# A change to a kernel

A Trainium2 kernel in raw Bass. Each change is traced through the code before it is run; then its result is given, and at the end why.

## The inputs

From the reference program:

~~~python
D_MODEL = 1024
BATCH = 1
SEQ = 1024
DEPTH = 2
DEC_BATCH = 1
DEC_SEQ = 64
PAST_LEN = 256
CHUNK = 64
HEAD_DIM = 64
ROPE_THETA = 10000.0
LN_EPS = 1e-5
D_FF = 4 * D_MODEL
A_WIDTH = D_MODEL // 2
A_GROUPS = 8
A_GROUP_DIM = A_WIDTH // A_GROUPS
A_CHUNK = 128
B_HEADS = (D_MODEL // 2) // HEAD_DIM
B_KV_HEADS = 2
B_GROUP = B_HEADS // B_KV_HEADS
B_WINDOW = 128
B_WIN_CHUNKS = B_WINDOW // CHUNK
C_HEADS = D_MODEL // HEAD_DIM
C_KV_HEADS = 4
C_GROUP = C_HEADS // C_KV_HEADS
IDX_HEADS = 4
IDX_DIM = 64
TOPK_MAX = 256
ATTN_QBLOCK = 128
N_EVEN = (DEPTH + 1) // 2
N_ODD = DEPTH // 2
ALPHA = (2.0 * DEPTH) ** 0.25
BETA = (8.0 * DEPTH) ** -0.25
B_Q = B_HEADS * HEAD_DIM
B_KV = B_KV_HEADS * HEAD_DIM
AB_IN = 2 * A_WIDTH + B_Q + 2 * B_KV
AB_OUT = A_WIDTH + B_Q
AB_SPLITS = (A_WIDTH, 2 * A_WIDTH, 2 * A_WIDTH + B_Q, 2 * A_WIDTH + B_Q + B_KV)
C_Q = C_HEADS * HEAD_DIM
C_KV = C_KV_HEADS * HEAD_DIM
C_QI = IDX_HEADS * IDX_DIM
C_OUT = C_Q
_drawn_inputs = setup_inputs
def setup_inputs(seed: int = 0) -> dict:
    key = jax.random.key(seed)
    ks = jax.random.split(key, 24)
    nrm = lambda k, shape, scale: jax.random.normal(k, shape, jnp.float32) * scale
    b_cache = min(B_WINDOW, PAST_LEN)
    return {
        "x_prompt": nrm(ks[0], (BATCH, SEQ, D_MODEL), 1.0),
        "x_sample": nrm(ks[1], (DEC_BATCH, DEC_SEQ, D_MODEL), 1.0),
        "cache_b_k": nrm(ks[2], (N_EVEN, DEC_BATCH, b_cache, B_KV_HEADS, HEAD_DIM), 1.0),
        "cache_b_v": nrm(ks[3], (N_EVEN, DEC_BATCH, b_cache, B_KV_HEADS, HEAD_DIM), 1.0),
        "cache_c_k": nrm(ks[4], (N_ODD, DEC_BATCH, PAST_LEN, C_KV_HEADS, HEAD_DIM), 1.0),
        "cache_c_v": nrm(ks[5], (N_ODD, DEC_BATCH, PAST_LEN, C_KV_HEADS, HEAD_DIM), 1.0),
        "cache_c_idx": nrm(ks[6], (N_ODD, DEC_BATCH, PAST_LEN, IDX_DIM), 1.0),
        "ab_w_in": nrm(ks[7], (N_EVEN, D_MODEL, AB_IN), D_MODEL ** -0.5),
        "a_ln_g": 1.0 + nrm(ks[8], (N_EVEN, A_WIDTH), 0.01),
        "a_ln_b": nrm(ks[9], (N_EVEN, A_WIDTH), 0.01),
        "a_ws": nrm(ks[10], (N_EVEN, A_GROUPS, A_CHUNK, A_CHUNK), A_CHUNK ** -0.5),
        "a_bs": 1.0 + nrm(ks[11], (N_EVEN, A_GROUPS, A_CHUNK), 0.01),
        "b_sinks": nrm(ks[12], (N_EVEN, B_HEADS), 0.5),
        "ab_w_out": nrm(ks[13], (N_EVEN, AB_OUT, D_MODEL), BETA * AB_OUT ** -0.5),
        "c_w_in": nrm(ks[14], (N_ODD, D_MODEL, C_IN), D_MODEL ** -0.5),
        "c_w_out": nrm(ks[15], (N_ODD, C_OUT, D_MODEL), BETA * C_OUT ** -0.5),
        "ln1_g": 1.0 + nrm(ks[16], (DEPTH, D_MODEL), 0.01),
        "ln1_b": nrm(ks[17], (DEPTH, D_MODEL), 0.01),
        "ln2_g": 1.0 + nrm(ks[18], (DEPTH, D_MODEL), 0.01),
        "ln2_b": nrm(ks[19], (DEPTH, D_MODEL), 0.01),
        "ff_w1": nrm(ks[20], (DEPTH, D_MODEL, D_FF), D_MODEL ** -0.5),
        "ff_w2": nrm(ks[21], (DEPTH, D_FF, D_MODEL), BETA * D_FF ** -0.5),
    }
def setup_inputs(seed=0):
    import zlib
    import numpy as np
    out = dict(_drawn_inputs(seed))
    spreads = {}
    factors = {'a_ln_g': 5.936,
     'a_ln_b': 5.743,
     'a_bs': 8.0,
     'b_sinks': 8.0,
     'ln1_g': 3.422,
     'ln1_b': 3.203,
     'ln2_g': 3.463,
     'ln2_b': 3.395,
     'cache_c_v': 2.927}
    for name, (base, spread) in spreads.items():
        noise = np.random.default_rng([zlib.crc32(name.encode()), seed]).standard_normal(out[name].shape)
        drawn = base * np.exp(spread * noise) if base else spread * noise
        out[name] = __import__('jax').numpy.asarray(drawn.astype(out[name].dtype))
    for name, factor in factors.items():
        out[name] = (out[name] * factor).astype(out[name].dtype)
    return out
~~~

## The kernel

This version passes the check below. Parts that the changes do not touch are left out, as marked.

~~~python
from contextlib import ExitStack
import numpy as np
import concourse.bass as bass
from concourse import mybir
ALU = mybir.AluOpType
ACT = mybir.ActivationFunctionType
F32 = mybir.dt.float32
F32R = mybir.dt.float32r
I32 = mybir.dt.int32
P = 128
D = 1024
KT = D // P
SEQ = 1024
DEC = 64
TOK = SEQ + DEC
NP_TILES = SEQ // P
NT = NP_TILES + 1
SAMPLE = NP_TILES
CHUNK = 64
HD = 64
HALF = HD // 2
D_FF = 4 * D
DEPTH = 2
ALPHA = (2.0 * DEPTH) ** 0.25
# ... lines 25 to 27 left out
A_WIDTH = D // 2
A_GROUPS = 8
A_GD = A_WIDTH // A_GROUPS
# ... lines 31 to 37 left out
C_Q = C_HEADS * HD
C_KVW = C_KV * HD
# ... lines 40 to 43 left out
COLS = 512
QUARTER = KT // 4
W_SLOTS = 5
FC = 256
N_FC = D_FF // FC
FT = FC // P
# ... lines 50 to 54 left out
IDX_COL = C_Q + 2 * C_KVW
IDX_W = C_QI + HD + IDX_HEADS
# ... lines 57 to 60 left out
OWN = NT + 1
# ... lines 62 to 69 left out
RING = 4
SCORED_EARLY = 3
BISECTED = [1, 2]
STEPS = 32
IDX_WIDTH = [max(nkeys(t) for t in C_RANKED[n::RING]) for n in range(RING)]
rows_of_slot = lambda sl: DEC if sl == OWN else P
KEY_QUADS = [range(s0, min(s0 + 4, KEY_SLOTS)) for s0 in range(0, KEY_SLOTS, 4)]
def tok(t):
    return t * P, t * P + rows(t)
RANGES = [(0, 384), (384, 768), (768, TOK)]
class Room:
    def __init__(self, nc, tag, at, end=None):
        self.nc, self.tag, self.at, self.end = nc, tag, at, end or nc.sbuf_usable_end
    def take(self, name, shape, dtype=F32):
        size = 4 * int(np.prod(shape[1:]))
        x = self.nc.alloc_sbuf_tensor_at(self.tag + name, shape, dtype, offset=self.at)
        self.at += -(-size // 32) * 32
        assert self.at <= self.end, (self.tag, name, self.at - self.end)
        return x
    def from_here(self, tag):
        return Room(self.nc, tag, self.at, self.end)
def encoder(nc, aps):
    with ExitStack() as ctx:
        base = Room(nc, "", -(-nc.sbuf_base // 64) * 64)
        act_at = base.at
        A = base.take("act", [P, NT, D])
        ident = base.take("ident", [P, P])
        ident_r = base.take("ident_r", [P, P], F32R)
        mhalf = base.take("minus_half", [P, 1])
        ps = ctx.enter_context(nc.psum_tensor("psum", [P, 8, COLS], F32))
        x2_stored, y_stored = [ctx.enter_context(nc.semaphore(n)) for n in ("x2_stored", "y_stored")]
        x2_dram = nc.dram_tensor("x2_scratch", (TOK, D), F32, kind="Internal").ap()
        aps = dict(aps, x2=x2_dram)
        keep_b = base.from_here("b_")
        va = keep_b.take("va", [P, NT, A_WIDTH])
        kb = keep_b.take("k", [P, NT + 1, P])
        vb = keep_b.take("v", [P, NT + 1, P])
        keep_c = base.from_here("c_")
        kc = keep_c.take("k", [P, NT + 2, C_KVW])
        vc = keep_c.take("v", [P, NT + 2, C_KVW])
        ki = keep_c.take("k_idx", [P, NT + 2, 2 * HD])
# ... lines 111 to 118 stand in the diff
        idx = {n: top.take(f"idx_scores{n}", [P, IDX_WIDTH[n]]) for n in [RING - 1, *range(RING - 1)]}
        top8 = top.take("top8", [P, RING, 8])
        bits = top.take("threshold_bits", [P, len(BISECTED)], I32)
        w1_at = (split.end - 2 * 4 * KT * FC) // 32 * 32
        piece = 4 * QUARTER * COLS
        early_c = EarlyPieces(nc, ctx, "c_in_", [base.at + n * 4 * QUARTER * IDX_W for n in range(3)],
# ... lines 125 to 140 stand in the diff
        self.pieces = [nc.alloc_sbuf_tensor_at(tag + f"w_early{n}", [P, QUARTER, width], F32, offset=at)
                       for n, at in enumerate(places)]
        self.w, self.columns = w.rearrange("(k p) n -> p k n", p=P), slice(c0, c0 + width)
    def load(self, eng, n):
        eng.dma_start(self.pieces[n][:], self.w[:, QUARTER * n:QUARTER * (n + 1), self.columns]).then_inc(self.arrived, 16)
class Stream:
    def __init__(self, nc, c, tag, room, w, chunks, done, early=(), early_arrived=None):
        self.early, self.early_arrived = early, early_arrived
        self.n_early = len(early)
        self.w = w.rearrange("(k p) n -> p k n", p=P)
        self.chunks = chunks
        self.n = 4 * len(chunks)
        self.raw = room.take("w_raw", [P, 2, QUARTER, COLS], F32)
        self.hi = room.take("w_hi", [P, W_SLOTS, QUARTER, COLS], F32R)
        self.lo = room.take("w_lo", [P, W_SLOTS, QUARTER, COLS], F32R)
        self.arrived = [c(nc.semaphore(tag + f"w_arrived{i}")) for i in range(2)]
        self.hi_made = c(nc.semaphore(tag + "w_hi_made"))
        self.lo_made = c(nc.semaphore(tag + "w_lo_made"))
        self.used = c(nc.semaphore(tag + "w_used"))
        self.done = done
# ... lines 161 to 172 left out
    def split_hi(self, act, n):
# ... lines 174 to 178 left out
        if n >= W_SLOTS:
# ... lines 180 to 182 left out
            else:
                act.wait_ge(self.done, NT * (j + 1))
        act.copy(self.hi[:, n % W_SLOTS, :, 0:w], self.raw_piece(n)).then_inc(self.hi_made, 1)
    def split_lo(self, dve, n):
        w = self.chunks[n // 4][1]
        dve.wait_ge(self.hi_made, n + 1)
        dve.tensor_tensor(self.lo[:, n % W_SLOTS, :, 0:w], self.raw_piece(n),
# ... lines 190 to 196 stand in the diff
            n = 4 * j + q
            if t == 0:
                pe.wait_ge(self.lo_made, n + 1)
            s = n % W_SLOTS
# ... lines 201 to 212 stand in the diff
        self.pool_tiles = NT - tail
        self.g = room.take(f"{name}_g", [P, width], F32)
        self.b = room.take(f"{name}_b", [P, width], F32)
        self.stats = room.take(f"{name}_stats", [P, 2, 6 * (width // COLS)], F32)
        self.mv = room.take(f"{name}_mv", [P, NT, 2], F32)
        self.var = room.take(f"{name}_var", [P, NT], F32)
        self.rstd = room.take(f"{name}_rstd", [P, NT], F32)
        self.shift = room.take(f"{name}_shift", [P, NT], F32)
        s = lambda what: c(nc.semaphore(tag + f"{name}_{what}"))
        self.loaded, self.chain, self.var_ready, self.rstd_ready = s("loaded"), s("chain"), s("var_ready"), s("rstd_ready")
        self.shift_ready, self.normalised, self.scaled, self.done = s("shift_ready"), s("normalised"), s("scaled"), s("done")
        self.tail_done = s("tail_done")
        self.links = 0
# ... lines 226 to 228 left out
    def link(self, dve, ins):
# ... lines 230 to 233 left out
        r, st = rows(t), self.stats[:, t % 2]
# ... lines 235 to 257 left out
    def offset(self, pool, x, t):
# ... lines 259 to 261 left out
        pool.wait_ge(self.scaled, t + 1)
        pool.tensor_tensor(x[0:r], x[0:r], self.b[0:r], ALU.add).then_inc(self.done if t < self.pool_tiles else self.tail_done, 1)
    def wait_done(self, eng, t):
        if t < self.pool_tiles:
            eng.wait_ge(self.done, t + 1)
        else:
            eng.wait_ge(self.tail_done, t - self.pool_tiles + 1)
def rope(dve, link, src, table, tmp, heads):
    r = src.shape[0]
    both = lambda c0, w: table[:, c0:c0 + w].unsqueeze(1).to_broadcast([r, heads, w])
# ... lines 272 to 278 stand in the diff
        c = s.enter_context
        chunks = [(0, COLS), (COLS, COLS), (2 * COLS, COLS), (3 * COLS, 2 * P)]
# ... lines 281 to 289 stand in the diff
        x_lo = c(nc.semaphore(tag + "x_lo_made"))
        evac_act = c(nc.semaphore(tag + "banks_read_by_scalar"))
        evac_dve = c(nc.semaphore(tag + "banks_read_by_vector"))
        chain = c(nc.semaphore(tag + "vector_chain"))
        consts = c(nc.semaphore(tag + "constants"))
        ident_copied = c(nc.semaphore(tag + "ident_copied"))
        ready = c(nc.semaphore(tag + "outputs_ready"))
# ... lines 297 to 328 left out
        def _(act):
            act.wait_ge(consts, 3)
            act.copy(ident_r[:], ident[:]).then_inc(ident_copied, 1)
# ... lines 332 to 338 stand in the diff
            x_high(1)
            for j in range(len(chunks)):
                for t in range(NT):
# ... lines 342 to 345 left out
                    if t == NT - 1:
                        for n in st.next_pieces(j):
# ... lines 348 to 356 stand in the diff
                    ln.normalise(act, va[:, NT - 1], NT - 1)
        @block.vector
        def _(dve):
            links = [0]
            def link(ins):
                links[0] += 1
                ins.then_inc(chain, 1)
                dve.wait_ge(chain, links[0])
# ... lines 365 to 371 stand in the diff
                st.split_lo(dve, n)
            for t in range(1, NT):
# ... lines 374 to 379 stand in the diff
                    turn = tmp[0:r, g % 2]
# ... lines 381 to 386 stand in the diff
                        if t >= 1:
                            ln.scale(dve, va[:, t - 1], t - 1)
                    if j == 2:
# ... lines 390 to 397 stand in the diff
                    if j == 3:
# ... lines 399 to 409 stand in the diff
        def _(pe):
            for j in range(len(chunks)):
                for t in range(NT):
                    g = j * NT + t
                    if j == 0:
                        pe.wait_ge(x_lo, t + 1)
                    before = g - 8
                    if before >= 0:
                        if before < 2 * NT:
# ... lines 419 to 425 stand in the diff
    tag = "ab_mix_"
    banks = [ps[:, i] for i in range(8)]
    with ExitStack() as s:
        c = s.enter_context
        sb = lambda name, shape: room.take(name, shape)
        sem = lambda name: c(nc.semaphore(tag + name))
# ... lines 432 to 438 left out
        S = sb("scores", [P, B_HEADS, 2 * P])
        E = sb("probs", [P, B_HEADS, 2 * P])
# ... lines 441 to 447 left out
        loaded, cache_arrived, stored = sem("loaded"), sem("cached_keys_arrived"), sem("outputs_stored")
# ... lines 449 to 531 left out
        def _(dve):
# ... lines 533 to 541 left out
            def gate(n):
# ... lines 543 to 547 left out
                else:
                    for g in range(A_GROUPS):
                        u = A[0:DEC, SAMPLE, g * A_GD:(g + 1) * A_GD]
                        ins = dve.scalar_tensor_tensor(out=u, in0=banks[n % 2 + 2][0:DEC, g * A_GD:(g + 1) * A_GD],
# ... lines 552 to 589 left out
        def _(pe):
# ... lines 591 to 645 left out
            def values(t):
# ... lines 647 to 649 left out
                for h in range(B_HEADS):
# ... lines 651 to 653 left out
                    for b in range(nb):
                        w = kwidth(t, b)
                        mm = pe.matmul(banks[6][0:r, h * HD:(h + 1) * HD], pT[0:w, h, b, 0:r],
                                       vb[0:w, first_slot(t) + b, kv * HD:(kv + 1) * HD], start=(b == 0), stop=(b == nb - 1))
                mm.then_inc(o_done, 1)
# ... lines 659 to 661 left out
            for t in range(NT):
                if t + 1 < NT:
                    scores(t + 1)
                p_transpose(t)
                if t + 2 < NT:
# ... lines 667 to 674 stand in the diff
        t, h = divmod(n, 2)
        r = rows(t)
        for b in range(4):
            c0 = (4 * h + b) * P
            mm = pe.transpose(self.bank_of(n)[:, b * P:b * P + r], self.A[0:r, t, c0:c0 + P], self.ident[0:r, 0:r])
# ... lines 680 to 687 stand in the diff
        act.wait_ge(self.turned, n + 1)
        act.copy(self.view(self.hi, n), self.bank(n)).then_inc(self.hi_made, 1)
# ... lines 690 to 696 stand in the diff
    G1 = FT * NR
    G2 = 2 * NT
    PAIRS = (N_FC - 4) // 2
    LAST = N_FC - 1
    LAG = 2
    RESID = 4
    tag = f"layer{layer}_"
    banks = [ps[:, i] for i in range(8)]
# ... lines 705 to 715 left out
    SHIFT = (4 - number[TAIL[0][0]]) % 8
    bank_number = lambda group: (number[group] + SHIFT) % 8
    emptied = lambda bank: max(k for k, group in enumerate(GROUPS) if bank_number(group) == bank) + 1
    with ExitStack() as s:
        c = s.enter_context
        sb = lambda name, shape, dt=F32: room.take(name, shape, dt)
        sem = lambda name: c(nc.semaphore(tag + name))
        chunks = [(0, COLS), (COLS, COLS)]
        done = sem("products_done")
        h_room = w_room.from_here(tag)
        st = Stream(nc, c, tag, w_room, w_out, chunks, done, early.pieces, early.arrived)
        w1_at = (w_room.end - 2 * 4 * KT * FC) // 32 * 32
# ... lines 728 to 747 stand in the diff
        h_done, relu_done, square_done = sem("h_product_done"), sem("relu_done"), sem("square_done")
# ... lines 749 to 755 stand in the diff
            if wait:
                sp.wait_ge(w1_lo_made, FT * i)
            sp.dma_start(w1_raw[:], w1[:, :, bass.ds(i, 1)].rearrange("p k n f -> p k (n f)")).then_inc(w1_in, 16)
        def load_w2(sp, i, wait):
            if wait:
                sp.wait_ge(w2_lo_made, i)
            sp.dma_start(w2_raw[:], w2[:, bass.ds(i, 1)].rearrange("p n f d -> p (n f) d")).then_inc(w2_in, 16)
        @block.sync
        def _(sp):
# ... lines 765 to 785 left out
            sp.wait_ge(freed, number[("out", 1, NT - 1)] + 1)
            ln2.load(sp)
            with sp.Fori(1, N_FC) as i:
# ... lines 789 to 794 stand in the diff
                a, b = tok(t)
                ln2.wait_done(sp, t)
                if layer == 0:
                    dst = aps["x2"][a:b]
                else:
                    dst = aps["y_prompt"][a:b] if t < SAMPLE else aps["y_sample"]
                sp.dma_start(dst, A[0:b - a, t]).then_inc(stored, 16)
            if layer == 1:
                sp.wait_ge(stored, 16 * NT)
# ... lines 804 to 907 left out
        def w2_low(dve, i):
            dve.wait_ge(w2_hi_made, i + 1)
            dve.tensor_tensor(w2_lo[:], w2_raw[:], w2_hi[:], ALU.subtract).then_inc(w2_lo_made, 1)
# ... lines 911 to 923 left out
        def add_y(dve, i, g):
# ... lines 925 to 930 left out
            if t == SAMPLE:
                dve.tensor_tensor(acc, banks[4 + g % 4][DEC:2 * DEC], acc, ALU.add).then_inc(y_low_read, 1)
                dve.wait_ge(y_low_read, 2 * i + j + 1)
            dve.tensor_tensor(acc, banks[4 + g % 4][0:r], acc, ALU.add).then_inc(y_read, 1)
        @block.vector
        def _(dve):
            def empty(kind, n):
                turns[kind].low(dve, n, freed)
            def add_resid(j, t):
                g, r = j * NT + t, rows(t)
                if t == NT - 1:
                    for n in st.next_pieces(j):
# ... lines 943 to 950 stand in the diff
                    if group in (("mix", 1), ("mix", 3)):
                        for n in EARLY_PIECES[group[1] // 2]:
# ... lines 953 to 960 stand in the diff
                        ln1.scale(dve, A[:, t - 1], t - 1)
                    add_resid(j, t)
                    if j == 1:
                        dve.wait_ge(freed, k + 1)
                        ln1.statistics(dve, A[:, t], t)
                        if t < FT:
                            w1_low(dve, 0, t)
            for i in range(2):
# ... lines 969 to 974 stand in the diff
            with dve.Fori(0, PAIRS) as m:
                for u in range(2):
                    i = 2 * m + (u + 2)
                    for f in range(FT):
# ... lines 979 to 992 left out
            for t in range(NT + LAG):
# ... lines 994 to 997 left out
                if t < NT:
                    add_y(dve, N_FC - 2, 2 * t)
                    add_y(dve, N_FC - 2, 2 * t + 1)
                    dve.wait_ge(y_read, G2 * (N_FC - 2) + 2 * t + 2)
# ... lines 1002 to 1005 left out
        def first_group(pe, i, g):
            f, n = divmod(g, NR)
            a, b = RANGES[n]
            if n == 0:
                pe.wait_ge(w1_lo_made, FT * i + f + 1)
# ... lines 1011 to 1019 stand in the diff
                pe.wait_ge(relu_done, G1 * i + g - 2)
                first_group(pe, i, g)
        def second_product(pe, i, buf, prior, last=False):
            pe.wait_ge(w2_lo_made, i + 1)
            pe.wait_ge(h_lo_made, G1 * i + G1)
            for g in range(G2):
# ... lines 1026 to 1031 left out
                bank = banks[4 + g % 4]
# ... lines 1033 to 1066 left out
        def _(pe):
            def turn_group(kind, n):
                k = number[(kind, n)]
                if k >= 8:
                    pe.wait_ge(freed, k - 7)
                if kind == "x1":
                    ln1.wait_done(pe, n // 2)
                turns[kind].transpose(pe, n)
            for k, group in enumerate(GROUPS[:number[TAIL[0][0]]]):
# ... lines 1076 to 1082 stand in the diff
                pe.wait_ge(freed, max(emptied(n), number[("x1", 2 * (-(-RANGES[n][1] // P) - 1) + 1)] + 1))
                first_group(pe, 0, n)
                if n < len(TAIL):
                    for group in TAIL[n]:
# ... lines 1087 to 1113 left out
    def __init__(self, nc, c, tag, first, idx, top8, wi, rel, where):
        self.first, self.idx, self.top8, self.wi, self.rel, self.where = first, idx, top8, wi, rel, where
        s = lambda what: c(nc.semaphore(tag + what))
        self.i_done, self.relu_done, self.mixed = s("idx_product_done"), s("relu_done"), s("idx_head_added")
        self.chain, self.barred = s("ranking_steps"), s("future_keys_barred")
        self.steps = 0
        self.last = {}
# ... lines 1121 to 1135 left out
        self.last[m] = self.steps
# ... lines 1137 to 1141 left out
        src, w = self.rel[0:r, i % 2, 0:nk], self.wi[0:r, t, i:i + 1]
# ... lines 1143 to 1166 left out
    def take(self, dve, ranks):
        self.find(dve, ranks)
        self.mark(dve, ranks)
# ... lines 1170 to 1172 left out
    def product(self, pe, out, q, m, ki_hh, ki_ll):
        t = C_RANKED[m]
        k0, nk = key0(t), nkeys(t)
        for c0 in range(0, nk, COLS):
            w = min(COLS, nk - c0)
            at = out[c0 // COLS][0:rows(t), 0:w]
            pe.matmul(at, q, ki_hh[:, k0 + c0:k0 + c0 + w], start=True, stop=False)
            mm = pe.matmul(at, q, ki_ll[:, k0 + c0:k0 + c0 + w], start=False, stop=True)
        mm.then_inc(self.i_done, 1)
class Bisect:
    def __init__(self, nc, c, tag, room, scored, bits):
        self.scored, self.bits = scored, bits
        n = len(BISECTED)
        self.sums = room.take("sign_sums", [P, n])
        self.flip = room.take("bits_to_flip", [P, n], I32)
        sem = lambda what: [c(nc.semaphore(tag + f"{what}{m}")) for m in BISECTED]
        self.summed, self.flips_made, self.moved = sem("signs_summed"), sem("flips_made"), sem("threshold_moved")
# ... lines 1190 to 1196 left out
    def move(self, dve, i, k):
        above = nkeys(C_RANKED[BISECTED[i]]) - 2 * TOPK
        bits, flip, bit = self.bits[:, i:i + 1], self.flip[:, i:i + 1], STEPS - 1 - k
# ... lines 1200 to 1205 left out
        elif bit > 0:
            ins = dve.scalar_tensor_tensor(out=bits, in0=flip, scalar=1 << (bit - 1), in1=bits,
                                           op0=ALU.bitwise_xor, op1=ALU.bitwise_xor)
        else:
            ins = dve.tensor_tensor(bits, flip, bits, ALU.bitwise_xor)
        ins.then_inc(self.moved[i], 1)
class Cut:
    def __init__(self, nc, c, tag, sb, scored, bits):
        n = len(BISECTED)
        self.scored, self.bits = scored, bits
        self.over, self.places = sb("over_threshold", [P, n]), sb("places_left", [P, n])
        self.up, self.step = sb("threshold_low", [P, n], I32), sb("threshold_step", [P, n], I32)
        self.normal, self.cut = sb("threshold_normal", [P, n]), sb("threshold", [P, n])
        self.chain, self.masked = c(nc.semaphore(tag + "cut_steps")), c(nc.semaphore(tag + "cuts_masked"))
        self.links = 0
# ... lines 1221 to 1238 left out
    def mask(self, dve, i, step, equal, counted):
# ... lines 1240 to 1257 left out
        else:
            dve.tensor_scalar(scored, ct, MASKED, None, ALU.mult).then_inc(self.masked, 1)
def copy_key_quad(copy, out, bank, quad):
    full = [sl for sl in quad if sl != OWN]
    last = copy(out[:, full[0] * P:(full[-1] + 1) * P], bank[:, 0:len(full) * P])
    if OWN in quad:
# ... lines 1264 to 1270 stand in the diff
                7: [(2, 0), (2, 1)], 8: [(2, 2), (2, 3)]}
    item_banks = lambda m, i: [4 + i] if m == 0 else [4 + i % 2 * 2, 5 + i % 2 * 2]
    with ExitStack() as s:
        c = s.enter_context
        chunks = [(IDX_COL, IDX_W), (C_Q, 2 * C_KVW), (0, COLS), (COLS, COLS)]
        done = c(nc.semaphore(tag + "products_done"))
# ... lines 1277 to 1282 stand in the diff
        ki_hh, ki_ll = [scratch.take(n, [P, KEY_SLOTS * P], F32R) for n in ("k_idx_hi_hi", "k_idx_lo_lo")]
        qi_tok = scratch.take("q_idx_split", [P, SCORED_EARLY, IDX_HEADS, 2, HD], F32R)
        qiS = scratch.take("q_idx_stacked", [P, SCORED_EARLY, IDX_HEADS, P], F32R)
        item_out = lambda m, i: ps[0:rows(C_RANKED[m]), item_banks(m, i)[0]:item_banks(m, i)[-1] + 1].rearrange(
# ... lines 1287 to 1291 left out
        for i, first in enumerate([2 * NT - 1, 2 * NT]):
# ... lines 1293 to 1300 left out
        loaded = c(nc.semaphore(tag + "table_and_caches_arrived"))
        read = c(nc.semaphore(tag + "banks_read"))
        chain = c(nc.semaphore(tag + "vector_chain"))
        stored = c(nc.semaphore(tag + "outputs_stored"))
# ... lines 1305 to 1309 left out
        HI_BANKS, LO_BANKS, Q_BANKS = [4, 5, 6], [7, 4, 5], [6, 4, 5]
# ... lines 1311 to 1315 left out
                    sp.dma_start(table[:, 0:NP_TILES], tiles(aps["rope"][0:SEQ])).then_inc(loaded, 16)
# ... lines 1317 to 1383 left out
        def _(dve):
# ... lines 1385 to 1392 left out
            for j in range(len(chunks)):
                for t in range(NT):
                    g, r = j * NT + t, rows(t)
                    turn = tmp[0:r]
                    slot = t if t < SAMPLE else OWN
                    bank = banks[g % 4][0:r]
# ... lines 1399 to 1403 left out
                        if half == 0 and j >= 2:
                            bisect.move(dve, i, k)
# ... lines 1406 to 1411 stand in the diff
                        dve.tensor_tensor(qi[0:r, t].rearrange("p (h d) -> p h d", d=HD), turn[:, 0, 0:IDX_HEADS],
                                          turn[:, 1, 0:IDX_HEADS], ALU.add)
                        twice = lambda i: turn[:, i, IDX_HEADS:IDX_HEADS + 1].to_broadcast([r, 2, HD])
                        dve.tensor_tensor(ki[0:r, slot].rearrange("p (h d) -> p h d", d=HD), twice(0), twice(1), ALU.add)
                        dve.tensor_copy(wi[0:r, t], bank[:, n * HD:IDX_W]).then_inc(read, 1)
                    elif j >= 2:
# ... lines 1418 to 1421 left out
                        dve.tensor_tensor(out, turn[:, 0], turn[:, 1], ALU.add).then_inc(read, 1)
# ... lines 1423 to 1448 left out
        def _(pe):
# ... lines 1450 to 1457 left out
            def beside(t):
# ... lines 1459 to 1464 left out
                if t == 2:
                    pe.wait_ge(il_made, len(KEY_PARTS))
                    pe.wait_ge(hi_copied, len(KEY_QUADS))
                    for n, quad in enumerate(KEY_QUADS):
                        for b, sl in enumerate(quad):
                            mm = turn(banks[LO_BANKS[n]], b * P, il[0:rows_of_slot(sl), sl])
# ... lines 1471 to 1484 left out
            for j in range(len(chunks)):
                for t in range(NT):
# ... lines 1487 to 1493 stand in the diff
    tag = "c_mix_"
    NS, HP = KEY_SLOTS, C_HEADS
# ... lines 1496 to 1515 left out
        for count, lo, hi in parts:
# ... lines 1517 to 1521 left out
    place, before, owner, at = {}, {}, {}, 0
# ... lines 1523 to 1526 left out
        before[use] = sorted({owner[b] for b in place[use] if b in owner})
# ... lines 1528 to 1538 left out
    with ExitStack() as s:
        c = s.enter_context
        sb = lambda name, shape, dt=F32: room.take(name, shape, dt)
        sem = lambda name: c(nc.semaphore(tag + name))
# ... lines 1543 to 1551 left out
        early = sb("early_mask", [P, 2 * P])
# ... lines 1553 to 1557 left out
        S = sb("scores", [P, 2, SEQ])
        E = sb("probs", [P, 2, SEQ])
# ... lines 1560 to 1572 left out
        banks = [ps[:, i] for i in range(8)]
        srows = rows_of_slot
        wide = lambda use, r, n: ps[0:r, place[use][0]:place[use][-1] + 1].rearrange("p b c -> p (b c)")[:, 0:n]
# ... lines 1576 to 1630 left out
            def copy(out, bank):
                act.wait_ge(turned, n[0] + 1)
                act.copy(out, bank).then_inc(copied, 1)
                n[0] += 1
# ... lines 1635 to 1945 left out
    aps, arrays = {}, {}
    for k, v in ins.items():
        arrays[f"in_{k}"] = v
        aps[k] = nc.dram_tensor(f"in_{k}", v.shape, mybir.dt.from_np(v.dtype), kind="ExternalInput").ap()
    for k, shape, _ in OUTPUTS:
        aps[k] = nc.dram_tensor(f"out_{k}", shape, F32, kind="ExternalOutput").ap()
# ... lines 1952 to 1954 left out
~~~

## The check

Each version is built for the chip and then run in the instruction-level simulator with its race detector on. The run must end, and the outputs must be finite and agree with the reference within bounds. A version can fail by a data race, a semaphore race, a deadlock, NaN or inf, wrong values, a read of memory that it has not written, or a refusal by the build. The simulator fills memory that was never written with NaN and refuses most reads of bytes that still belong to an earlier tile.

## Change 1, to the kernel above

~~~diff
--- before.py
+++ after.py
@@ -111,8 +111,8 @@
         qi = keep_c.take("q_idx", [P, NT, C_QI])
         wi = keep_c.take("w_idx", [P, NT, IDX_HEADS])
         split = Room(nc, "", max(keep_b.at, keep_c.at))
-        xt_hi = split.take("xt_hi", [P, KT, TOK], F32R)
-        xt_lo = split.take("xt_lo", [P, KT, TOK], F32R)
+        wide = split.from_here("layer_")
+        xt, xw = Split(split, SEQ), Split(wide, TOK)
         top_at = (nc.sbuf_usable_end - 4 * (sum(IDX_WIDTH) + 8 * RING + 2 * 8)) // 32 * 32
         top = Room(nc, "c_", top_at)
         rank0_at = top_at + 4 * (IDX_WIDTH[RING - 1] + IDX_WIDTH[0] - nkeys(C_RANKED[0]))
@@ -125,16 +125,28 @@
                               aps["c_w_in"], IDX_COL, IDX_W)
         early_0 = EarlyPieces(nc, ctx, "out0_", [w1_at + n * piece for n in range(3)], aps["ab_w_out"], 0, COLS)
         early_1 = EarlyPieces(nc, ctx, "out1_", [top_at - piece, top_at], aps["c_w_out"], 0, COLS)
-        block_ab_in(nc, aps, split.from_here("ab_in_"), keep_b.from_here("ab_in_"), A, xt_hi, xt_lo, va, kb, vb, ident, ident_r, mhalf, ps)
+        block_ab_in(nc, aps, split.from_here("ab_in_"), keep_b.from_here("ab_in_"), A, xt, va, kb, vb, ident, ident_r, mhalf, ps)
         block_ab_mixer(nc, aps, split.from_here("ab_mix_"), A, va, kb, vb, ident, early_0, ps)
-        block_layer(nc, aps, base.from_here("layer0_"), split.from_here("layer0w_"), 0, aps["x"], aps["ab_w_out"], A,
-                    xt_hi, xt_lo, ident, mhalf, x2_stored, early_0, ps, early_c)
+        block_layer(nc, aps, base.from_here("layer0_"), wide.from_here("layer0w_"), 0, aps["x"], aps["ab_w_out"], A,
+                    xw, xt, ident, mhalf, x2_stored, early_0, ps, early_c)
         block_c_in(nc, aps, Room(nc, "c_in_", split.at, rank0_at), Room(nc, "c_in_scratch_", act_at, act_at + 4 * NT * D),
-                   A, xt_hi, xt_lo, kc, vc, ki, qi, wi, idx, top8, bits, ident_r, x2_stored, early_c, ps)
+                   A, xt, kc, vc, ki, qi, wi, idx, top8, bits, ident_r, x2_stored, early_c, ps)
         block_c_mixer(nc, Room(nc, "c_mix_", max(keep_b.at, keep_c.at), top_at - piece), A, kc, vc, ki, qi, wi, idx, top8, bits,
                       ident, ident_r, early_1, ps)
-        block_layer(nc, aps, base.from_here("layer1_"), split.from_here("layer1w_"), 1, aps["x2"], aps["c_w_out"], A,
-                    xt_hi, xt_lo, ident, mhalf, y_stored, early_1, ps)
+        block_layer(nc, aps, base.from_here("layer1_"), wide.from_here("layer1w_"), 1, aps["x2"], aps["c_w_out"], A,
+                    xw, xt, ident, mhalf, y_stored, early_1, ps)
+class Split:
+    def __init__(self, room, columns):
+        self.hi = room.take("xt_hi", [P, KT, columns], F32R)
+        self.lo = room.take("xt_lo", [P, KT, TOK + DEC], F32R)
+    def high(self, ks, t):
+        a, b = tok(t)
+        return self.hi[:, ks, a:b] if t < SAMPLE else self.lo[:, ks, TOK:TOK + DEC]
+    def low(self, ks, t):
+        a, b = tok(t)
+        return self.lo[:, ks, a:b]
+    def sample(self, k):
+        return self.lo[:, k, SEQ:TOK + DEC]
 class EarlyPieces:
     def __init__(self, nc, ctx, tag, places, w, c0, width):
         self.arrived = ctx.enter_context(nc.semaphore(tag + "early_arrived"))
@@ -190,7 +202,7 @@
                           self.hi[:, n % W_SLOTS, :, 0:w], ALU.subtract).then_inc(self.lo_made, 1)
     def next_pieces(self, j):
         return range(4 * j + W_SLOTS, min(4 * j + 4 + W_SLOTS, self.n))
-    def product(self, pe, out, t, j, xt_hi, xt_lo):
+    def product(self, pe, out, t, j, xt):
         a, b = tok(t)
         w = self.chunks[j][1]
         for q in range(4):
@@ -201,12 +213,29 @@
             for k in range(QUARTER):
                 kk = QUARTER * q + k
                 first, last = kk == 0, kk == KT - 1
-                pe.matmul(out[0:b - a, 0:w], xt_hi[:, kk, a:b], self.hi[:, s, k, 0:w], start=first, stop=False)
-                pe.matmul(out[0:b - a, 0:w], xt_hi[:, kk, a:b], self.lo[:, s, k, 0:w], start=False, stop=False)
-                mm = pe.matmul(out[0:b - a, 0:w], xt_lo[:, kk, a:b], self.hi[:, s, k, 0:w], start=False, stop=last)
+                r, w_hi, w_lo = b - a, self.hi[:, s, k, 0:w], self.lo[:, s, k, 0:w]
+                if t < SAMPLE:
+                    pe.matmul(out[0:r, 0:w], xt.high(kk, t), w_hi, start=first, stop=False)
+                    pe.matmul(out[0:r, 0:w], xt.high(kk, t), w_lo, start=False, stop=False)
+                    mm = pe.matmul(out[0:r, 0:w], xt.low(kk, t), w_hi, start=False, stop=last)
+                else:
+                    if not last:
+                        pe.matmul(out[0:2 * r, 0:w], xt.sample(kk), w_hi, start=first, stop=False)
+                    mm = pe.matmul(out[0:r, 0:w], xt.high(kk, t), w_lo, start=False, stop=False)
+                    if last:
+                        mm = pe.matmul(out[0:2 * r, 0:w], xt.sample(kk), w_hi, start=False, stop=True)
             if t == NT - 1 and q < 3:
                 mm.then_inc(self.used, 1)
         mm.then_inc(self.done, 1)
+class Fold:
+    def __init__(self, nc, c, tag):
+        self.low_copied, self.folded = c(nc.semaphore(tag + "sample_low_copied")), c(nc.semaphore(tag + "sample_folded"))
+        self.n = 0
+    def add(self, dve, out, bank):
+        self.n += 1
+        dve.tensor_copy(out, bank[DEC:2 * DEC, 0:out.shape[1]]).then_inc(self.low_copied, 1)
+        dve.wait_ge(self.low_copied, self.n)
+        dve.tensor_tensor(out, bank[0:DEC, 0:out.shape[1]], out, ALU.add).then_inc(self.folded, 1)
 class Norm:
     def __init__(self, nc, c, tag, room, name, width, g_row, b_row, tail=0):
         self.width, self.g_row, self.b_row = width, g_row, b_row
@@ -272,7 +301,7 @@
     dve.tensor_tensor(tmp[:, 0, 0:heads], src, both(0, HD), ALU.mult)
     dve.tensor_tensor(tmp[:, 1, 0:heads, 0:HALF], src[:, :, HALF:HD], both(HD, HALF), ALU.mult)
     link(dve.tensor_tensor(tmp[:, 1, 0:heads, HALF:HD], src[:, :, 0:HALF], both(HD + HALF, HALF), ALU.mult))
-def block_ab_in(nc, aps, room, x_room, A, xt_hi, xt_lo, va, kb, vb, ident, ident_r, mhalf, ps):
+def block_ab_in(nc, aps, room, x_room, A, xt, va, kb, vb, ident, ident_r, mhalf, ps):
     tag = "ab_in_"
     banks = [ps[:, i] for i in range(8)]
     with ExitStack() as s:
@@ -281,9 +310,11 @@
         done = c(nc.semaphore(tag + "products_done"))
         st = Stream(nc, c, tag, room, aps["ab_w_in"], chunks, done)
         ln = Norm(nc, c, tag, room, "a_ln", A_WIDTH, aps["a_ln_g"], aps["a_ln_b"])
+        tmp = x_room.from_here(tag).take("rope_tmp", [P, 2, 2, 8, HD], F32)
         xr = x_room.take("xt_raw", [P, 2, KT, P], F32)
         table = room.take("rope_table", [P, NT, P], F32)
-        tmp = room.take("rope_tmp", [P, 2, 2, 8, HD], F32)
+        fold = Fold(nc, c, tag)
+        other = lambda g, w: tmp[0:DEC, (g + 1) % 2].rearrange("p a h d -> p (a h d)")[:, 0:w]
         x_arrived = [c(nc.semaphore(tag + f"x_arrived{i}")) for i in range(2)]
         table_arrived = c(nc.semaphore(tag + "table_arrived"))
         x_hi = c(nc.semaphore(tag + "x_hi_made"))
@@ -332,7 +363,7 @@
             def x_high(t):
                 a, b = tok(t)
                 act.wait_ge(x_arrived[t % 2], 16 * (t // 2 + 1))
-                act.copy(xt_hi[:, :, a:b], xr[:, t % 2, :, 0:b - a]).then_inc(x_hi, 1)
+                act.copy(xt.high(slice(0, KT), t), xr[:, t % 2, :, 0:b - a]).then_inc(x_hi, 1)
             x_high(0)
             for n in range(4):
                 st.split_hi(act, n)
@@ -348,9 +379,14 @@
                             st.split_hi(act, n)
                     if j < 2:
                         g, r = j * NT + t, rows(t)
-                        act.wait_ge(done, g + 1)
                         out = A[0:r, t, 0:A_WIDTH] if j == 0 else va[0:r, t]
-                        act.activation(out, banks[g % 8][0:r], ACT.Gelu_apprx_tanh).then_inc(evac_act, 1)
+                        if t < SAMPLE:
+                            act.wait_ge(done, g + 1)
+                            src = banks[g % 8][0:r]
+                        else:
+                            act.wait_ge(fold.folded, j + 1)
+                            src = other(g, COLS)
+                        act.activation(out, src, ACT.Gelu_apprx_tanh).then_inc(evac_act, 1)
                     if j == 1 and t >= 1:
                         ln.normalise(act, va[:, t - 1], t - 1)
                 if j == 1:
@@ -365,7 +401,7 @@
             def x_low(t):
                 a, b = tok(t)
                 dve.wait_ge(x_hi, t + 1)
-                dve.tensor_tensor(xt_lo[:, :, a:b], xr[:, t % 2, :, 0:b - a], xt_hi[:, :, a:b],
+                dve.tensor_tensor(xt.low(slice(0, KT), t), xr[:, t % 2, :, 0:b - a], xt.high(slice(0, KT), t),
                                   ALU.subtract).then_inc(x_lo, 1)
             x_low(0)
             for n in range(4):
@@ -374,6 +410,7 @@
                 x_low(t)
             st.split_lo(dve, 4)
             dve.wait_ge(table_arrived, 32)
+            dve.wait_ge(x_lo, NT)
             for j in range(len(chunks)):
                 for t in range(NT):
                     g, r = j * NT + t, rows(t)
@@ -381,6 +418,13 @@
                     if t == NT - 1:
                         for n in st.next_pieces(j):
                             st.split_lo(dve, n)
+                    if t == SAMPLE:
+                        dve.wait_ge(done, g + 1)
+                        if j >= 2:
+                            dve.wait_ge(evac_act, 2 * NT)
+                            dve.wait_ge(evac_dve, g - 2 * NT)
+                        fold.add(dve, other(g, chunks[j][1]), banks[g % 8])
+                        dve.wait_ge(fold.folded, j + 1)
                     if j == 1:
                         dve.wait_ge(evac_act, g + 1)
                         ln.statistics(dve, va[:, t], t)
@@ -390,8 +434,8 @@
                         dve.wait_ge(done, g + 1)
                         if t >= 2:
                             dve.wait_ge(evac_dve, t - 1)
-                        src = banks[g % 8][0:r].rearrange("p (h d) -> p h d", d=HD)
-                        rope(dve, link, src, table[0:r, t], turn, 8)
+                        product = banks[g % 8][0:r] if t < SAMPLE else other(g, COLS)
+                        rope(dve, link, product.rearrange("p (h d) -> p h d", d=HD), table[0:r, t], turn, 8)
                         out = A[0:r, t, A_WIDTH:D].rearrange("p (g kv d) -> p kv g d", kv=B_KV, d=HD)
                         two = lambda i: turn[:, i].rearrange("p (kv g) d -> p kv g d", kv=B_KV)
                         dve.tensor_tensor(out, two(0), two(1), ALU.add).then_inc(evac_dve, 1)
@@ -399,11 +443,11 @@
                         slot = t if t < SAMPLE else NT
                         dve.wait_ge(done, g + 1)
                         dve.wait_ge(evac_dve, g - 1 - 2 * NT)
-                        src = banks[g % 8][0:r, 0:P].rearrange("p (h d) -> p h d", d=HD)
-                        rope(dve, link, src, table[0:r, t], turn, 2)
+                        product = banks[g % 8][0:r, 0:2 * P] if t < SAMPLE else other(g, 2 * P)
+                        rope(dve, link, product[:, 0:P].rearrange("p (h d) -> p h d", d=HD), table[0:r, t], turn, 2)
                         dve.tensor_tensor(kb[0:r, slot].rearrange("p (h d) -> p h d", d=HD),
                                           turn[:, 0, 0:2], turn[:, 1, 0:2], ALU.add).then_inc(ready, 1)
-                        dve.tensor_copy(vb[0:r, slot], banks[g % 8][0:r, P:2 * P]).then_inc(evac_dve, 1)
+                        dve.tensor_copy(vb[0:r, slot], product[:, P:2 * P]).then_inc(evac_dve, 1)
                 if j == 1:
                     ln.scale(dve, va[:, NT - 1], NT - 1)
         @block.tensor
@@ -419,7 +463,7 @@
                             pe.wait_ge(evac_act, before + 1)
                         else:
                             pe.wait_ge(evac_dve, before + 1 - 2 * NT)
-                    st.product(pe, banks[g % 8], t, j, xt_hi, xt_lo)
+                    st.product(pe, banks[g % 8], t, j, xt)
 def block_ab_mixer(nc, aps, room, A, va, kb, vb, ident, early, ps):
     CACHE, OWN = SAMPLE, NT
     KEY_ORDER = [*range(NP_TILES), OWN, CACHE]
@@ -667,8 +711,8 @@
                     q_transpose(t + 2)
                 values(t)
 class Turn:
-    def __init__(self, nc, c, tag, name, A, xt_hi, xt_lo, ident, bank_of):
-        self.A, self.hi, self.lo, self.ident, self.bank_of = A, xt_hi, xt_lo, ident, bank_of
+    def __init__(self, nc, c, tag, name, A, hi, lo, ident, bank_of):
+        self.A, self.hi, self.lo, self.ident, self.bank_of = A, hi, lo, ident, bank_of
         self.turned = c(nc.semaphore(tag + f"{name}_turned"))
         self.hi_made = c(nc.semaphore(tag + f"{name}_hi_made"))
     def transpose(self, pe, n):
@@ -680,8 +724,7 @@
         mm.then_inc(self.turned, 1)
     def view(self, x, n):
         t, h = divmod(n, 2)
-        a, b = tok(t)
-        return x[:, 4 * h:4 * h + 4, a:b]
+        return x(slice(4 * h, 4 * h + 4), t)
     def bank(self, n):
         return self.bank_of(n)[:].rearrange("p (b q) -> p b q", q=P)[:, :, 0:rows(n // 2)]
     def high(self, act, n):
@@ -690,7 +733,7 @@
     def low(self, dve, n, freed):
         dve.wait_ge(self.hi_made, n + 1)
         dve.tensor_tensor(self.view(self.lo, n), self.bank(n), self.view(self.hi, n), ALU.subtract).then_inc(freed, 1)
-def block_layer(nc, aps, room, w_room, layer, resid, w_out, A, xt_hi, xt_lo, ident, mhalf, stored, early, ps, next_early=None):
+def block_layer(nc, aps, room, w_room, layer, resid, w_out, A, xw, xt, ident, mhalf, stored, early, ps, next_early=None):
     w1 = aps["ff_w1"][layer].rearrange("(k p) (n f) -> p k n f", p=P, f=FC)
     w2 = aps["ff_w2"][layer].rearrange("(n f p) d -> p n f d", p=P, f=FT)
     NR = len(RANGES)
@@ -728,20 +771,21 @@
         top = Room(nc, tag, w1_at)
         assert w_room.at <= top.at
         w1_hi, w1_lo = [top.take(n, [P, KT, FC], F32R) for n in ("w1_hi", "w1_lo")]
-        w2_hi, w2_lo = [h_room.take(n, [P, FT, D], F32R) for n in ("w2_hi", "w2_lo")]
+        w2_hi = h_room.take("w2_hi", [P, FT, D], F32R)
         h = h_room.take("h_split", [P, 2, FT, 2 * TOK], F32R)
         h_hi = lambda buf, f, a, b: h[:, buf, f, a:b]
         h_lo = lambda buf, f, a, b: h[:, buf, f, TOK + DEC + a:TOK + DEC + b] if a < SEQ else h[:, buf, f, TOK:TOK + DEC]
         assert h_room.at <= w1_at
+        w1_raw, w2_raw = sb("w1_raw", [P, KT, FC]), sb("w2_raw", [P, FT, D])
+        w2_lo = room.from_here(tag).take("w2_lo", [P, FT, D], F32R)
         ln1 = Norm(nc, c, tag, room, "ln1", D, aps["ln1_g"][layer:layer + 1], aps["ln1_b"][layer:layer + 1])
-        w1_raw, w2_raw = sb("w1_raw", [P, KT, FC]), sb("w2_raw", [P, FT, D])
         h_raw = sb("h_raw", [P, 2, 384])
         xr = room.from_here(tag).take("resid", [P, RESID, COLS], F32)
         ln2 = Norm(nc, c, tag, room, "ln2", D, aps["ln2_g"][layer:layer + 1], aps["ln2_b"][layer:layer + 1], tail=2)
         r_arrived = [sem(f"resid_arrived{i}") for i in range(RESID)]
-        freed, scaled = sem("banks_freed"), sem("alpha_scaled")
-        turns = {"mix": Turn(nc, c, tag, "mix", A, xt_hi, xt_lo, ident, lambda n: banks[bank_number(("mix", n))]),
-                 "x1": Turn(nc, c, tag, "x1", A, xt_hi, xt_lo, ident, lambda n: banks[bank_number(("x1", n))])}
+        freed, scaled, high_added = sem("banks_freed"), sem("alpha_scaled"), sem("sample_high_added")
+        turns = {"mix": Turn(nc, c, tag, "mix", A, xw.high, xw.low, ident, lambda n: banks[bank_number(("mix", n))]),
+                 "x1": Turn(nc, c, tag, "x1", A, lambda ks, t: xw.hi[:, ks, slice(*tok(t))], xw.low, ident, lambda n: banks[bank_number(("x1", n))])}
         w1_in, w2_in = sem("w1_arrived"), sem("w2_arrived")
         w1_hi_made, w1_lo_made = sem("w1_hi_made"), sem("w1_lo_made")
         w2_hi_made, w2_lo_made = sem("w2_hi_made"), sem("w2_lo_made")
@@ -749,7 +793,7 @@
         h_hi_made, h_lo_made = sem("h_hi_made"), sem("h_lo_made")
         y_done, y_read, y_low_read = sem("y_product_done"), sem("y_banks_read"), sem("y_low_rows_read")
         x2_freed = sem("x2_banks_freed")
-        turn2 = Turn(nc, c, tag, "x2", A, xt_hi, xt_lo, ident, lambda n: banks[n % 4])
+        turn2 = Turn(nc, c, tag, "x2", A, xt.high, xt.low, ident, lambda n: banks[n % 4])
         reads_before = lambda g: g - 3 if g >= 4 else max(x for x in range(G2) if x % 4 == g % 4) + 1 - G2
         block = c(nc.Block())
         def load_w1(sp, i, wait):
@@ -789,6 +833,7 @@
                 load_w1(sp, i, True)
                 load_w2(sp, i, True)
             if next_early is not None:
+                sp.wait_ge(w1_lo_made, FT * N_FC)
                 for n in range(len(next_early.pieces)):
                     next_early.load(sp, n)
             for t in range(NT):
@@ -943,8 +988,13 @@
                         st.split_lo(dve, n)
                 dve.wait_ge(r_arrived[g % RESID], 16 * (g // RESID + 1))
                 dve.wait_ge(done, g + 1)
-                dve.scalar_tensor_tensor(out=A[0:r, t, j * COLS:(j + 1) * COLS], in0=xr[0:r, g % RESID], scalar=ALPHA,
-                                         in1=banks[bank_number(("out", j, t))][0:r], op0=ALU.mult, op1=ALU.add).then_inc(freed, 1)
+                out, bank = A[0:r, t, j * COLS:(j + 1) * COLS], banks[bank_number(("out", j, t))]
+                added = dve.scalar_tensor_tensor(out=out, in0=xr[0:r, g % RESID], scalar=ALPHA, in1=bank[0:r], op0=ALU.mult, op1=ALU.add)
+                if t == SAMPLE:
+                    added.then_inc(high_added, 1)
+                    dve.wait_ge(high_added, j + 1)
+                    added = dve.tensor_tensor(out, bank[DEC:2 * DEC], out, ALU.add)
+                added.then_inc(freed, 1)
             for k, group in enumerate(GROUPS):
                 if group[0] != "out":
                     empty(*group)
@@ -953,8 +1003,6 @@
                             st.split_lo(dve, n)
                     if group == ("x1", 2 * (NT - 1 - LAG) + 1):
                         ln1.scale(dve, A[:, NT - 1], NT - 1)
-                    if group == ("x1", 2 * (NT - 2) + 1):
-                        w2_low(dve, 0)
                 else:
                     _, j, t = group
                     if j == 1 and t >= 1:
@@ -969,6 +1017,9 @@
                 for f in range(FT):
                     h_low(dve, i, i, f)
                     w1_low(dve, i + 1, f)
+                if i == 0:
+                    ln1.wait_done(dve, NT - 1)
+                    w2_low(dve, 0)
             for g in range(G2):
                 add_y(dve, 0, g)
             w2_low(dve, 1)
@@ -1011,9 +1062,9 @@
             out = banks[g % 3][:, 0:b - a]
             for k in range(KT):
                 w = slice(f * P, (f + 1) * P)
-                pe.matmul(out, w1_hi[:, k, w], xt_hi[:, k, a:b], start=(k == 0), stop=False)
-                pe.matmul(out, w1_hi[:, k, w], xt_lo[:, k, a:b], start=False, stop=False)
-                mm = pe.matmul(out, w1_lo[:, k, w], xt_hi[:, k, a:b], start=False, stop=(k == KT - 1))
+                pe.matmul(out, w1_hi[:, k, w], xw.hi[:, k, a:b], start=(k == 0), stop=False)
+                pe.matmul(out, w1_hi[:, k, w], xw.lo[:, k, a:b], start=False, stop=False)
+                mm = pe.matmul(out, w1_lo[:, k, w], xw.hi[:, k, a:b], start=False, stop=(k == KT - 1))
             mm.then_inc(h_done, 1)
         def first_product(pe, i):
             for g in range(G1):
@@ -1076,7 +1127,7 @@
                 if group[0] == "out":
                     _, j, t = group
                     pe.wait_ge(freed, max(k - 7, number[("mix", 2 * t + 1)] + 1 if j == 0 else 0))
-                    st.product(pe, banks[bank_number(group)], t, j, xt_hi, xt_lo)
+                    st.product(pe, banks[bank_number(group)], t, j, xw)
                 else:
                     turn_group(*group)
             for n in range(NR):
@@ -1264,7 +1315,7 @@
         last = copy(out[:, OWN * P:OWN * P + DEC], bank[:, len(full) * P:len(full) * P + DEC])
     return last
 KEY_PARTS = [(slice(0, OWN), P), (slice(OWN, KEY_SLOTS), DEC)]
-def block_c_in(nc, aps, room, scratch, A, xt_hi, xt_lo, kc, vc, ki, qi, wi, idx, top8, bits, ident_r, x2_stored, early, ps):
+def block_c_in(nc, aps, room, scratch, A, xt, kc, vc, ki, qi, wi, idx, top8, bits, ident_r, x2_stored, early, ps):
     tag = "c_in_"
     banks = [ps[:, i] for i in range(8)]
     ITEMS_AT = {4: [(0, i) for i in range(IDX_HEADS)], 5: [(1, 0), (1, 1)], 6: [(1, 2), (1, 3)],
@@ -1277,6 +1328,7 @@
         st = Stream(nc, c, tag, room, aps["c_w_in"], chunks, done, early.pieces, early.arrived)
         table = room.take("rope_table", [P, NT, P], F32)
         tmp = room.take("rope_tmp", [P, 2, 8, HD], F32)
+        whole, fold = A[0:DEC, SAMPLE, COLS:D], Fold(nc, c, tag)
         over = scratch.from_here(tag)
         ih, il = [scratch.take(n, [P, KEY_SLOTS, P], F32R) for n in ("k_idx_split_hi", "k_idx_split_lo")]
         rel = over.take("relu", [P, 2, SEQ])
@@ -1406,6 +1458,10 @@
                     dve.wait_ge(done, g + 1)
                     if g >= 1:
                         dve.wait_ge(read, g)
+                    if t == SAMPLE:
+                        fold.add(dve, whole[:, 0:chunks[j][1]], banks[g % 4])
+                        dve.wait_ge(fold.folded, j + 1)
+                        bank = whole
                     if j == 0:
                         n = IDX_HEADS + 1
                         rope(dve, link, bank[:, 0:n * HD].rearrange("p (h d) -> p h d", d=HD), table[0:r, t], turn, n)
@@ -1487,7 +1543,7 @@
                     g = j * NT + t
                     if g >= 4:
                         pe.wait_ge(read, g - 3)
-                    st.product(pe, banks[g % 4], t, j, xt_hi, xt_lo)
+                    st.product(pe, banks[g % 4], t, j, xt)
                     if j == 1:
                         beside(t)
 def block_c_mixer(nc, room, A, kc, vc, ki, qi, wi, idx, top8, bits, ident, ident_r, next_early, ps):
~~~

### Trace

1. Hunks in order.
 - `encoder`: `xt = Split(split, SEQ)` and `xw = Split(wide, TOK)` start at the same byte; the layers get `wide`.
 - `Split`: the sample's high part sits in `lo` columns 1088:1152, its low part in 1024:1088.
 - `Stream.product`: the sample uses two matmuls per k tile, one of 128 output rows.
 - `Fold`: copies bank rows 64:128, then adds rows 0:64.
 - `block_ab_in`: `rope_tmp` moves over `xt_raw`; `other(g, w)` holds the folded sample; a wait on `x_lo`.
 - `Turn`: `hi` and `lo` become callables.
 - `block_layer`: `w1_raw` and `w2_raw` come first, `w2_lo` overlays `ln1`, `w2_low(dve, 0)` moves, `sp.wait_ge(w1_lo_made, FT * N_FC)` is new, and `add_resid` adds in two steps.
 - `block_c_in`: `whole` is `A[0:DEC, SAMPLE, COLS:D]`.

2. Space. Call the split start S. `xt` takes 8*1024*4 + 8*1152*4 = 32768 + 36864 = 69632 bytes; the old pair took 2*8*1088*4 = 69632, so `split.at` stays. `xw` takes 34816 + 36864 = 71680. The layer stream is 8192 + 20480 + 20480 = 49152, ending at S+120832. The old `h_room` ended at S + 69632 + 16384 + 34816 = S+120832, which met its assert. The new `h_room` ends at S+71680+43008 = S+114688. Both asserts hold.

3. Product for the sample. `sample(kk)` is columns 1024:1152, [low | high], so rows 0:64 get low*w_hi and rows 64:128 get high*w_hi. `xt.high(kk, t)` with `w_lo` adds to rows 0:64. At kk=0 the 128-row matmul carries start=True, clearing the bits of all four quadrants before the 64-row one. At kk=7 the 64-row one goes first and the 128-row one stops and signals. Rows 0:64 plus 64:128 give all three terms. For q<3, `mm` is the later of the pair, and matmuls complete in order, so `used` is sound.

4. Fold operands: `tensor_copy` reads PSUM from partition 64 and writes SBUF from 0; the add has one PSUM and one SBUF input. `add_y` already has a `[DEC:2 * DEC]` operand beside a partition-0 one. The rule on differing start quadrants concerns two SBUF inputs, which none of these has. The copy-to-add hazard is closed by `dve.wait_ge(self.low_copied, self.n)`.

5. Does `tmp` trample `xr`? Both are 8192 bytes at `keep_b` end, base+28672 to base+36864, below S = base+37536. Each `x_low` waits for `x_hi`, and `dve.wait_ge(x_lo, NT)` stands before the j loop. Every DMA write, ScalarE read and VectorE read of `xr` is therefore over before `tmp` is written.

6. `other` slots. g=8 uses half 1, g=17 half 0, g=26 half 1 (turn 0), g=35 half 0 (turn 1). ScalarE reads g=8 and g=17 after `folded` 1 and 2. At g=18 the rope writes half 0; earlier VectorE waited `evac_act` 18, so ScalarE's read of g=17 is over. At g=26 the waits are `evac_act` 18 and `evac_dve` 8, all eight earlier tiles. At g=27 the rope writes half 1, last read by the g=26 rope, whose final instruction was linked and waited on. At g=35 `evac_dve` 17 covers g=34.

7. Deadlock in `ab_in`? ScalarE at g=8 first makes pieces 5..8, the last after `done` 9, then waits for `folded` 1. VectorE makes the same low pieces, then folds after `done` 9. TensorE needs `evac_act` 9 only at g=16. At j=1, t=8 the fold precedes VectorE's `evac_act` 18 wait. There is no cycle. Bank 0 is also released only after the fold's reads, through ScalarE's wait.

8. Layer transposes. `mix` writes the sample's high into `xw.lo` 1088:1152; `x1` writes `xw.hi` 1024:1088, which `first_group` reads as `xw.hi[:, k, a:b]` up to 1088. The x1 low overwrites 1024:1088 only after the sample's out products and norm. `turn2` writes `xt`, with another row pitch over all of `xw`. Is any `xw` read still pending? The last norm needs the last second product, which TensorE issues after the first products of chunk 15, and matmuls complete in order, so every first product of chunk 15 has finished.

9. `w2_lo` lies at base+16384 to base+24576, exactly `ln1_g` and `ln1_b`. `ln1.wait_done(dve, NT - 1)` means `done` 9, after every scale and offset. Its later position: SP loads w1 chunk 1 before waiting for `w2_lo_made` 1, so `w1_low(1)` at i=0 can run, and `w2_low(0)` comes before `h_low(1)`. The tensor driver's order at lines 1087 to 1113 is left out; a second product 0 placed after first product 1 fits, since i=0 depends only on chunk 0 products.

10. `h_split` now starts over stream slot 0. All out products precede the tail groups on TensorE, and `h_done` follows them in order, so those weights are dead when h is written.

11. Early pieces for `c_in`: 3*2592 = 7776 bytes at base, inside `w1_raw` (8192). The low pieces of w1 number 2*16 = 32, and SP waits for 32. TensorE needs that count at chunk 15 too, so the wait is met. ScalarE's reads precede the low pieces.

12. `add_resid` for the sample: `high_added` reaches 1 and 2 for j=0 and 1, the waits match, and `freed` still rises once per group.

13. `whole` in `c_in`. Scratch takes 11264 (ih, il) + 11264 (ki pair) + 6144 + 6144 = 34816 bytes. `whole` starts at 8*4096 + 2048 = 34816: no overlap among printed takes. Each fold at g=8, 17, 26, 35 follows `dve.wait_ge(read, g)`, so its previous use is over. At j=3 any q output in that half is written after the linked rope has read `whole`. TensorE reuses a bank after `read`, which follows the fold.

14. Is the layer 0 store of `A` for the sample finished when g=8 folds into `whole`? The printed layer waits for `stored` only with layer 1; `x2_stored` goes to `block_c_in` for this. VectorE's opening lines 1385 to 1392 are left out, so the wait's position is not seen. This stays an open risk, not a finding.

15. Weighing. No printed line fails. The riskiest new access is the fold into `whole` against the x2 store, whose closing line is unprinted; next is `w2_lo` over `ln1`, closed by `ln1.wait_done(dve, NT - 1)`. A pass is forecast; a data race at `whole` is the leading alternative.

Verdict before the run: it passes the check (chance of passing: 75 in 100).

### Result

The version passed the check. It also gave the right result on a Trainium2 chip.

## Why change 1 passed

A near version failed with a data race:

~~~text
RaceCondition: Single-core race (core 0)
READ(layer0_w2_lo_2723) without proper synchronization with prior op WRITE(c_in_w_early0_71) that updates c_in_early_arrived to 16, but this READ only waited on c_in_early_arrived >= 0. The prior op is SDMA packets on HWDGE queue of SP (qSPDynamicHW) engines 0,1,2,3,4,5,6,7,8,9,10,11,12,13,14,15 (#101 on engine 0).
Prior Instruction I-2813 :  SP DMACopy out=[dt.float32@c_in_w_early0_71_set:[[648, 128], [324, 2], [1, 324]]] in=[dt.float32@in_c_w_in_set+1536:[[1860, 128], [238080, 2], [1, 324]]] queue=qSPDynamicHW mode=Copy oob_is_err=True cce_op=AluOpType.bypass single_packet=False ant_dge_precooked=True  update:S[c_in_early_arrived]+=16
[cut]
~~~

From that version to this one:

~~~diff
--- before.py
+++ after.py
@@ -777,7 +777,7 @@
         h_lo = lambda buf, f, a, b: h[:, buf, f, TOK + DEC + a:TOK + DEC + b] if a < SEQ else h[:, buf, f, TOK:TOK + DEC]
         assert h_room.at <= w1_at
+        w1_raw, w2_raw = sb("w1_raw", [P, KT, FC]), sb("w2_raw", [P, FT, D])
         w2_lo = room.from_here(tag).take("w2_lo", [P, FT, D], F32R)
         ln1 = Norm(nc, c, tag, room, "ln1", D, aps["ln1_g"][layer:layer + 1], aps["ln1_b"][layer:layer + 1])
-        w1_raw, w2_raw = sb("w1_raw", [P, KT, FC]), sb("w2_raw", [P, FT, D])
         h_raw = sb("h_raw", [P, 2, 384])
         xr = room.from_here(tag).take("resid", [P, RESID, COLS], F32)
@@ -834,4 +834,5 @@
                 load_w2(sp, i, True)
             if next_early is not None:
+                sp.wait_ge(w1_lo_made, FT * N_FC)
                 for n in range(len(next_early.pieces)):
                     next_early.load(sp, n)
~~~

Layer 0's tail loads three 2592-byte `c_in` pieces (7776 bytes) at `base.at`, where the layer room starts. This version puts `w1_raw` there (8192 bytes), then `w2_raw`, so `w2_lo` starts 16384 bytes on, clear of the pieces. What remains is whether `w1_raw` is dead when the pieces are loaded.

`sp.wait_ge(w1_lo_made, FT * N_FC)` settles that. `FT * N_FC` is 2 * 16 = 32, the count after chunk 15's last low part, the last read of `w1_raw`.

The near version placed `w2_lo` first, over `base`, and had no such wait. `w2_lo` is read by the second products to the end of the layer. Its message names a READ of `layer0_w2_lo` against the SP DMA write of `c_in_w_early0`. The reader is likely a late second product on TensorE, since the message does not print the reading instruction. The rule, from the message, is that a read that follows an SP DMA's write of the same bytes needs an ordering wait. The passing kernel before the change had `ln1` at `base`, whose gain and bias are dead by then. The new wait alone with the old placement was not run; it would not cover the reads of `w2_lo`.

The trace in hindsight. The forecast was right. Step 11 decided it: 3*2592 = 7776 bytes lie inside `w1_raw`, and SP waits for 32. Step 9 adds that `w2_lo` starts at base+16384. The sums of steps 2, 5, 9, 11 and 13 recount the same. One detail is false: step 8 has `turn2` write over all of `xw`, but by step 2 `xt` takes 69632 bytes and `xw` 71680, so the last 2048 bytes of `xw` are not overwritten; its conclusion stands. The ranking in step 15 passed over the early pieces in favour of `whole`. Steps 9 and 14 name left-out lines; step 13's q output and step 11's ScalarE order rest on them unsaid. The pass settles, for the simulator, the x2 store against `whole` and the order of second product 0.

To carry over. When buffers in a room are reordered or overlaid, list in bytes what an early DMA for the next block writes there, and check that its issue waits for the last reader of whichever buffer now holds those bytes.
